# A change to a kernel

A Trainium2 kernel in Tile. Each change is traced through the code before it is run; then its result is given, and at the end why.

## The inputs

From the reference program:

~~~python
D_MODEL = 1024
BATCH = 1
SEQ = 1024
DEPTH = 1
MEM_LEN = 256
M_HEADS = 4
M_DQK = 128
M_DV = 256
CHUNK = 128
CONV_K = 4
D_HEADS = 8
D_HD = 64
D_DV = 2 * D_HD
Q_BLOCK = 128
C_HEADS = 4
C_DQK = 128
C_DV = 256
D_FF = 4 * D_MODEL
N_BRANCH = 3
EPS = 1e-6
M_QK_W = M_HEADS * M_DQK
M_V_W = M_HEADS * M_DV
D_Q_W = D_HEADS * 2 * D_HD
D_V_W = D_HEADS * D_DV
C_Q_W = C_HEADS * C_DQK
C_V_W = C_HEADS * C_DV
IN_SPLIT_SIZES = (M_QK_W, M_QK_W, M_V_W, M_HEADS, M_HEADS, M_V_W, D_Q_W, D_Q_W, D_V_W, C_Q_W)
IN_COLS = sum(IN_SPLIT_SIZES)
kernel_name = 'hybrid_mlstm_diffattn_memxattn_block'
_drawn_inputs = setup_inputs
def setup_inputs(seed: int = 0) -> dict:
    key = jax.random.key(seed)
    ks = iter(jax.random.split(key, 40))
    def nrm(shape, scale):
        return scale * jax.random.normal(next(ks), shape, jnp.float32)
    def gain(shape):
        return 1.0 + nrm(shape, 0.02)
    L = DEPTH
    return {
        'x': nrm((BATCH, SEQ, D_MODEL), 1.0),
        'mem': nrm((BATCH, MEM_LEN, D_MODEL), 1.0),
        'norm_mix_g': gain((L, D_MODEL)),
        'w_in': nrm((L, D_MODEL, IN_COLS), D_MODEL ** -0.5),
        'b_igate': nrm((L, M_HEADS), 0.1),
        'b_fgate': jnp.linspace(3.0, 6.0, M_HEADS, dtype=jnp.float32)[None, :] + nrm((L, M_HEADS), 0.1),
        'conv_w': nrm((L, CONV_K, 2 * M_QK_W), CONV_K ** -0.5),
        'conv_b': nrm((L, 2 * M_QK_W), 0.02),
        'm_norm_g': gain((L, M_V_W)),
        'dq_norm_g': gain((L, D_HD)),
        'dk_norm_g': gain((L, D_HD)),
        'lam_q1': nrm((L, D_HD), 0.1),
        'lam_k1': nrm((L, D_HD), 0.1),
        'lam_q2': nrm((L, D_HD), 0.1),
        'lam_k2': nrm((L, D_HD), 0.1),
        'subln_g': gain((L, D_DV)),
        'cq_norm_g': gain((L, C_DQK)),
        'ck_norm_g': gain((L, C_DQK)),
        'mem_norm_g': gain((L, D_MODEL)),
        'w_mem_kv': nrm((L, D_MODEL, C_Q_W + C_V_W), D_MODEL ** -0.5),
        'w_gate': nrm((L, D_MODEL, N_BRANCH * D_MODEL), D_MODEL ** -0.5),
        'b_gate': nrm((L, N_BRANCH * D_MODEL), 0.02),
        'w_proj_m': nrm((L, M_V_W, D_MODEL), M_V_W ** -0.5),
        'w_proj_d': nrm((L, D_V_W, D_MODEL), D_V_W ** -0.5),
        'w_proj_c': nrm((L, C_V_W, D_MODEL), C_V_W ** -0.5),
        'w_out': nrm((L, D_MODEL, D_MODEL), D_MODEL ** -0.5),
        'norm_mlp_g': gain((L, D_MODEL)),
        'w_up': nrm((L, D_MODEL, D_FF), D_MODEL ** -0.5),
        'w_down': nrm((L, D_FF, D_MODEL), D_FF ** -0.5),
    }
def setup_inputs(seed=0):
    import zlib
    import numpy as np
    out = dict(_drawn_inputs(seed))
    spreads = {}
    factors = {'norm_mix_g': 2.979,
     'b_igate': 64.0,
     'conv_b': 61.391,
     'm_norm_g': 46.861,
     'dq_norm_g': 6.212,
     'dk_norm_g': 6.11,
     'lam_k2': 3.673,
     'subln_g': 34.201,
     'cq_norm_g': 8.0,
     'ck_norm_g': 8.0,
     'mem_norm_g': 8.0,
     'b_gate': 8.0,
     'norm_mlp_g': 8.98}
    for name, (base, spread) in spreads.items():
        noise = np.random.default_rng([zlib.crc32(name.encode()), seed]).standard_normal(out[name].shape)
        drawn = base * np.exp(spread * noise) if base else spread * noise
        out[name] = __import__('jax').numpy.asarray(drawn.astype(out[name].dtype))
    for name, factor in factors.items():
        out[name] = (out[name] * factor).astype(out[name].dtype)
    return out
~~~

## The kernel

This version passes the check below. Parts that the changes do not touch are left out, as marked.

~~~python
import math
from contextlib import ExitStack, contextmanager
import numpy as np
import concourse.bass as bass
import concourse.tile as tile
from concourse import mybir
from concourse.masks import make_identity
F32 = mybir.dt.float32
F32R = mybir.dt.float32r
AF = mybir.ActivationFunctionType
ALU = mybir.AluOpType
AX = mybir.AxisListType
PSUM = bass.MemoryType.PSUM
P = 128
D = 1024
S = 1024
NT = 8
NK = 8
EPS = 1e-6
# ... lines 20 to 28 left out
    def tile(self, shape, dt, tag, name):
        return self.pools[int(tag[-1])].tile(shape, dt, tag=tag, name=name)
# ... lines 31 to 33 left out
    def tile(self, *a, **k):
        self.i += 1
        return self.pools[self.i % len(self.pools)].tile(*a, **k)
# ... lines 37 to 44 left out
class Layer:
    def __init__(self, tc, a, out):
        self.tc, self.nc, self.a, self.out = tc, tc.nc, a, out
        self.V, self.A = tc.nc.vector, tc.nc.scalar
        self.n = 0
    def name(self, s):
        self.n += 1
        return f"{s}_{self.n}"
# ... lines 53 to 72 left out
    def split(self, hi, lo, src, scale=None):
# ... lines 74 to 77 left out
        else:
            nc.scalar.activation(hi, src, AF.Copy, scale=scale)
            nc.vector.scalar_tensor_tensor(out=lo, in0=src, scalar=scale, in1=f32(hi), op0=ALU.mult, op1=ALU.subtract)
# ... lines 81 to 91 left out
    def rsqrt_mean(self, r, ss, width, n):
        g = self.nc.gpsimd
        g.tensor_scalar(r, ss, 1.0 / width, EPS, op0=ALU.mult, op1=ALU.add)
        g.tensor_tensor(out=r, in0=r, in1=self.mhalf[:, 0:n], op=ALU.pow)
# ... lines 96 to 137 left out
    def consts(self, tmp):
# ... lines 139 to 141 left out
        self.mhalf = cp.tile([P, 32], F32, name="mhalf")
        nc.gpsimd.memset(self.mhalf, -0.5)
# ... lines 144 to 159 left out
        nc.vector.scalar_tensor_tensor(
            out=d[:, 33:34], in0=v[:, R_CQ : R_CQ + 1], scalar=128.0**-0.5, in1=v[:, R_CK : R_CK + 1],
            op0=ALU.mult, op1=ALU.mult,
        )
        self.gc = d[:, 33:34]
        nc.vector.scalar_tensor_tensor(
            out=d[:, 34:35], in0=v[:, R_DQ : R_DQ + 1], scalar=64.0**-0.5, in1=v[:, R_DK : R_DK + 1],
            op0=ALU.mult, op1=ALU.mult,
# ... lines 168 to 180 left out
    def norm_rows(self, src, r1, scr):
        nc = self.nc
        nc.scalar.activation(scr, src, AF.Square, accum_out=r1)
        self.rsqrt_mean(r1, r1, D, 1)
        nc.vector.tensor_scalar_mul(src, src, r1)
    def mem_kv(self, pool, tmp, xs):
# ... lines 187 to 201 left out
        self.mv = pool.tile([P, 2, 2, D], F32R, name="mv")
# ... lines 203 to 210 left out
        for t in range(2):
# ... lines 212 to 214 left out
            scr = tmp.tile([P, D], F32, tag="sq", name=self.name("scr"))
# ... lines 216 to 218 left out
            self.rsqrt_mean(r4, r4, 128, 4)
            for h in range(4):
                nc.vector.tensor_scalar_mul(kr[:, h * P : (h + 1) * P], kr[:, h * P : (h + 1) * P], r4[:, h : h + 1])
            pt = self.tp_tile()
            for h in range(4):
                nc.tensor.transpose(pt[:, h * P : (h + 1) * P], kr[:, h * P : (h + 1) * P], self.ident)
            p4 = pt.rearrange("p (h t) -> p h t", h=4)
# ... lines 226 to 233 left out
    def phase_x(self, kv, tmp):
        nc, a = self.nc, self.a
        def load(src, tag):
            x = tmp.tile([P, D], F32, tag=tag, name=self.name(tag))
            nc.sync.dma_start(x, src)
            return x
        def norm(x):
            r = tmp.tile([P, 1], F32, tag="r1", name=self.name("r1"))
            scr = tmp.tile([P, D], F32, tag="sq", name=self.name("scr"))
# ... lines 243 to 248 left out
        xs = [load(a["x"][t * P : (t + 1) * P, :], "xk") for t in range(NT)]
# ... lines 250 to 267 left out
    def branch_c(self, pool):
        nc, a = self.nc, self.a
        V = nc.vector
# ... lines 271 to 273 left out
        def stream():
            for t in range(NT):
# ... lines 276 to 287 left out
                self.rsqrt_mean(r4, r4, 128, 4)
# ... lines 289 to 293 left out
        def turn(t):
            pt = self.tp_tile()
            for h in range(4):
                self.transpose(pt[:, h * P : (h + 1) * P], Q[t][0][:, h * P : (h + 1) * P])
            qT = pool.tile([P, 2, 512], F32R, tag="cqT", name=self.name("cqT"))
            self.split(qT[:, 0], qT[:, 1], pt, self.gc)
            Q[t].append(qT)
        def scores(t):
# ... lines 302 to 310 left out
            V.scalar_tensor_tensor(out=mx[:, 4:8], in0=mx[:, 0:4], scalar=-1.0, in1=r4, op0=ALU.mult, op1=ALU.mult)
            pe = pool.tile([P, D], F32, tag="cpe", name=self.name("cpe"))
# ... lines 313 to 323 left out
        def ptr(hf, h, j):
            pt = self.tp_tile()
            for i in range(4):
                c = h * 256 + j * P
                self.transpose(pt[:, i * P : (i + 1) * P], pr[hf * 4 + i][:, c : c + P])
            t = pool.tile([P, 2, 512], F32R, tag="cpT", name=self.name("cpT"))
            self.split(t[:, 0], t[:, 1], pt)
# ... lines 331 to 346 left out
        add = lambda p, f, *x: items.append((p, lambda: f(*x)))
        for t in range(NT):
# ... lines 349 to 413 left out
    def m_gates(self, pool, gi, gf):
        nc = self.nc
        V = nc.vector
# ... lines 417 to 431 left out
        V.tensor_scalar(s, w, 1.0 / 15, 1.0 / 13, op0=ALU.mult, op1=ALU.add)
# ... lines 433 to 435 left out
        V.scalar_tensor_tensor(out=s, in0=s, scalar=2.0, in1=u, op0=ALU.mult, op1=ALU.mult)
        V.scalar_tensor_tensor(out=s, in0=f_, scalar=0.0, in1=s, op0=ALU.min, op1=ALU.subtract)
        V.memset(z, 0.0)
        V.tensor_tensor_scan(b, s, z, 0.0, op0=ALU.add, op1=ALU.add)
        V.tensor_sub(aa, i_, b)
        V.tensor_tensor_scan(ca, aa, aa, NEG, op0=ALU.max, op1=ALU.max)
# ... lines 442 to 484 left out
    def branch_m(self, pool, gp, tail):
        nc, a = self.nc, self.a
        V, G = nc.vector, nc.gpsimd
# ... lines 488 to 497 left out
        wqk, wv, wo = ({} for _ in range(3))
# ... lines 499 to 539 left out
        def conv(hd, hf, j, ps):
# ... lines 541 to 551 left out
            V.tensor_scalar(
                c, x[:, 3:515], cw(3), self.vec[:, R_CB + ft : R_CB + ft + 1], op0=ALU.mult, op1=ALU.add
            )
            for q in range(3):
                V.scalar_tensor_tensor(out=c, in0=x[:, q : q + 512], scalar=cw(q), in1=c, op0=ALU.mult, op1=ALU.add)
            th = pool.tile([P, 512], F32, tag="cth", name=self.name("cth"))
            nc.scalar.activation(th, c, AF.Tanh, scale=0.5)
            V.scalar_tensor_tensor(out=c, in0=th, scalar=1.0, in1=c, op0=ALU.add, op1=ALU.mult)
# ... lines 560 to 578 left out
        def krows(hd, hf):
            h = H[hd, hf]
            k_ = h["cv"][1]
            pt = self.tp_tile()
            for i in range(4):
                self.transpose(pt[:, i * P : (i + 1) * P], k_[:, i * P : (i + 1) * P])
            ks = pool.tile([P, 2, 512], F32R, tag="ks", name=self.name("ks"))
            for i in range(4):
                s = slice(i * P, (i + 1) * P)
                r = W + hf * 16 + hd + i * 4
                self.split(ks[:, 0, s], ks[:, 1, s], pt[:, s], self.gcol[:, r : r + 1])
# ... lines 590 to 606 left out
        def scores(hd, hf):
            h = H[hd, hf]
            qh, kh, ngb = h[0], h[1], h["ngb"]
            st = self.tp_tile()
            for i in range(4):
                s = slice(i * P, (i + 1) * P)
                self.mm3(st[:, s], (kh[:, 0, s], kh[:, 1, s]), (qh[:, 0, s], qh[:, 1, s]), True, True)
            V.tensor_mul(ngb, ngb, st)
# ... lines 615 to 617 left out
        def chunk(hd, hf, i):
# ... lines 619 to 629 left out
            C, Ch = H.get("C"), H.get("Ch")
            if t < NT - 1:
# ... lines 632 to 635 left out
            if t < NT - 1:
# ... lines 637 to 639 left out
                else:
                    V.scalar_tensor_tensor(
                        out=Cn, in0=C, scalar=self.decay[:, r : r + 1], in1=up, op0=ALU.mult, op1=ALU.add
# ... lines 643 to 653 left out
            if i == 3:
                self.rsqrt_mean(ss[:, 4:8], ss[:, 0:4], 256, 4)
        def final(hd, hf, m):
# ... lines 657 to 664 left out
            pt = self.tp_tile()
            for i in range(4):
                self.transpose(pt[:, i * P : (i + 1) * P], hS[:, i, m * P : (m + 1) * P])
            V.scalar_tensor_tensor(out=tho, in0=tho, scalar=1.0, in1=pt, op0=ALU.add, op1=ALU.mult)
# ... lines 669 to 677 left out
        def stream():
            for t in range(NT):
# ... lines 680 to 701 left out
        add = lambda p, f, *x: items.append((p, lambda: f(*x)))
# ... lines 703 to 723 left out
        for n in range(8):
# ... lines 725 to 727 left out
            kt, st, ch, fi = (9, 2, 14, 34) if n == 0 else (-2, 2, 7, 33) if n == 1 else (-16, -8, 3, 29)
            if n >= 1:
                add(e + kt - 6, inter, hd, hf)
                add(e + st - 4, decays, hd, hf)
            else:
                add(e + 9, inter, hd, hf)
                add(e + 9, decays, hd, hf)
                st = 10
            add(e + kt, krows, hd, hf)
            add(e + st, scores, hd, hf)
# ... lines 738 to 764 left out
    def d_gemm(self, pool, kv):
        nc = self.nc
        V, A = self.V, self.A
        self.after, self.prep = [], []
        def turns(raws, rr, vh):
# ... lines 770 to 772 left out
            def turn(c):
                pt = self.other_tile()
                for i in range(4):
                    self.transpose(pt[:, i * P : (i + 1) * P], raws[i][:, c].rearrange("p a d -> p (a d)"))
                return pt
            def q_(c):
                lo = slice(64 - c * 64, 128 - c * 64)
                pt = turn(c)
                A.activation(qT[:, c], pt, AF.Copy, scale=self.gd)
                V.scalar_tensor_tensor(
                    out=qT[lo, c], in0=pt[lo], scalar=self.gd[lo], in1=f32(qT[lo, c]), op0=ALU.mult, op1=ALU.subtract
# ... lines 784 to 788 left out
            def k_(c):
                pt = turn(2 + c)
                A.copy(kd[:, c], pt)
                V.tensor_sub(kl[:, c], pt, f32(kd[:, c]))
# ... lines 793 to 795 left out
            return [(lambda: q_(0), none), (lambda: q_(1), scale), (lambda: k_(0), none), (lambda: k_(1), none)]
        def evict(ps, i, raws, vh, rr):
# ... lines 798 to 805 left out
            def rest():
                V.tensor_reduce(rr[:, i], scr.rearrange("p (a d) -> p a d", a=4), axis=AX.X, op=ALU.add)
                if i == 3:
                    rl = rr.rearrange("p a b -> p (a b)")
                    self.rsqrt_mean(rl, rl, 64, 16)
# ... lines 811 to 826 left out
    def branch_d(self, pool, dw):
        nc = self.nc
        self.pinned = True
        V, A = self.V, self.A = InOrder(self.tc, nc.vector), InOrder(self.tc, nc.scalar)
# ... lines 831 to 841 left out
        def ahead(tile):
            for _ in range((1, 1, 1, 1, 1, 1, 0, 2)[tile % 8]):
# ... lines 844 to 846 left out
                elif len(self.dw.get(7, ())) == NK:
# ... lines 848 to 852 left out
        def scores(s, c):
# ... lines 854 to 857 left out
            if c == 0:
                info[s] = [
                    [pool.tile([P, D], F32, tag=f"dpe{q}", name=self.name("dpe")) for q in range(2)],
# ... lines 861 to 864 left out
            q_ = qT[:, c, i * P : (i + 1) * P]
            for h2 in range(hf + 1):
                w_ = 512 if h2 < hf else (i + 1) * P
                o = sc[:, h2 * 512 : h2 * 512 + w_]
                self.mm(o, q_, kv[hd * 2 + h2][1][:, c, 0:w_], start=True, stop=False)
                self.mm(o, q_, kv[hd * 2 + h2][2][:, c, 0:w_], start=False, stop=True)
            V.tensor_tensor_reduce(
                out=sc[:, 0:n], in0=sc[:, 0:n], in1=self.tmask[:, D - n : D], scale=1.0, scalar=-3.0e38,
                op0=ALU.add, op1=ALU.max, accum_out=t8[:, c : c + 1],
            )
            V.scalar_tensor_tensor(
                out=t8[:, 2 + c : 3 + c], in0=t8[:, c : c + 1], scalar=-1.0, in1=rr[:, i, c : c + 1],
                op0=ALU.mult, op1=ALU.mult,
# ... lines 878 to 884 left out
        def combine(s):
# ... lines 886 to 888 left out
            V.scalar_tensor_tensor(
                out=t8[:, 7:8], in0=t8[:, 7:8], scalar=t8[:, 4:5], in1=self.nlam, op0=ALU.mult, op1=ALU.mult
            )
            V.scalar_tensor_tensor(
                out=pe[0][:, 0:n], in0=pe[1][:, 0:n], scalar=t8[:, 7:8], in1=pe[0][:, 0:n], op0=ALU.mult, op1=ALU.add
            )
        def turn(s, h2):
            hf, i = divmod(s % 8, 4)
            nb = 4 if h2 < hf else i + 1
            pt = self.tp_tile()
            for j in range(nb):
                c0 = (h2 * 4 + j) * P
                self.transpose(pt[:, j * P : (j + 1) * P], info[s][0][0][:, c0 : c0 + P])
# ... lines 902 to 904 left out
            return (
                lambda: A.copy(aT[:, 0, 0:n], pt[:, 0:n]),
                lambda: V.tensor_sub(aT[:, 1, 0:n], pt[:, 0:n], f32(aT[:, 0, 0:n])),
            )
        def values(s):
# ... lines 910 to 928 left out
            V.scalar_tensor_tensor(
                out=o[:, i], in0=po[:, 128:256], scalar=t8[:, 6:7], in1=o[:, i], op0=ALU.mult, op1=ALU.add
            )
        def norm(hh, part):
            o = oS[hh]
            if part == 0:
# ... lines 935 to 937 left out
            if part == 1:
                so = pool.tile([P, 4], F32, tag="dso", name=self.name("dso"))
                V.tensor_reduce(so, sums[hh].rearrange("p (a d) -> p a d", a=4), axis=AX.X, op=ALU.add)
                self.rsqrt_mean(so, so, 128, 4)
                sums[hh] = so
            if part == 2:
                V.tensor_mul(o, o, sums[hh].unsqueeze(2).broadcast_to([P, 4, P]))
            if part == 3:
                pt = self.tp_tile()
                for i in range(4):
                    self.transpose(pt[:, i * P : (i + 1) * P], o[:, i])
                y = pool.tile([P, 512], F32, tag="y", name=self.name("yd"))
                A.activation(y, pt, AF.Copy, scale=self.gsub)
# ... lines 951 to 1013 left out
        self.V, self.A = nc.vector, nc.scalar
# ... lines 1015 to 1022 left out
    def mlp(self, one, gl, sp, rb, ssq, E):
        tc, nc, a = self.tc, self.nc, self.a
        V0, S0, A0, G0 = nc.vector, nc.sync, nc.scalar, nc.gpsimd
        V, S, A, G = (InOrder(tc, e) for e in (V0, S0, A0, G0))
        half = lambda d, f, hf: d[f, :, hf * 512 : (hf + 1) * 512]
        one_ = lambda n: E(name=n, bufs=1)
        xo2, xo3, acc0, wop1, xtp, xrp, xo0, xo1, wr0, wr1, wop2, top, wop3, ev, wr3, wr2 = (
            one_(n)
            for n in (
                "xo2", "xo3", "acc0", "wop1", "xtp", "xrp", "xo0", "xo1", "wr0", "wr1", "wop2", "top", "wop3", "ev",
                "wr3", "wr2",
            )
        )
        slots = (xo0, xo1, xo2, xo3)
        wrp, wop = Ring([wr0, wr1, wr2, wr3]), Ring([wop1, wop2, wop3])
        self.pinned = True
        mv = self.mm
        ups = [(0, (0, 1)), (1, (0, 1, 2, 3)), (0, (2, 3))] + [(u, (0, 1, 2, 3)) for u in range(2, 16)]
        srcs = [a["wup"][u][:, kp] for u, kps in ups for kp in kps]
        nup = len(srcs)
        srcs += [a["wdown"][g][:, q] for g, qs in self.PASSES for q in qs]
        raws, W = [], []
        def raw(S=S):
            n = len(raws)
            if n < len(srcs):
                r = wrp.tile([P, 8, P], F32, tag="wraw", name=self.name("wraw"))
                S.dma_start(r[:, 0:4], srcs[n])
                raws.append(r)
        def wsum(n, G=G):
            if n < len(srcs):
                r = raws[n]
                G.tensor_add(r[:, 4], r[:, 0], r[:, 3])
                G.tensor_sub(r[:, 5], r[:, 4], r[:, 1])
                G.tensor_sub(r[:, 6], r[:, 1], r[:, 0])
                G.tensor_sub(r[:, 7], r[:, 2], r[:, 5])
        def wsp(A=A, V=V):
            m = len(W)
            if m < len(srcs):
                wo = wop.tile([P, 7, 2, P], F32R, tag="wo", name=self.name("wo"))
                split(wo[:, :, 0], wo[:, :, 1], raws[m][:, 1:8], A, V)
                W.append(wo)
        def split(hi, lo, src, A=A, V=V):
            A.copy(hi, src)
            V.tensor_sub(lo, src, f32(hi))
        def sums(b, V=V, G=G):
            t = xtp.tile([P, 4, 512], F32, tag="xt", name=self.name("xts"))
            G.tensor_sub(t[:, 2], b[:, 2], b[:, 0])
            V.tensor_sub(t[:, 0], b[:, 0], b[:, 1])
            V.tensor_sub(t[:, 1], b[:, 2], t[:, 0])
            V.tensor_sub(t[:, 3], b[:, 3], t[:, 1])
            return t
        X = {}
        def up_x(kp, A=A, V=V, G=G):
            b = xrp.tile([P, 4, 512], F32, tag="xr", name=self.name("xr"))
            S0.dma_start(
                b.rearrange("p (k h) n -> p k (h n)", k=2), self.h2d[2 * kp : 2 * kp + 2].rearrange("k p n -> p k n")
            )
            xo = slots[kp].tile([P, 7, 2, 512], F32R, tag="xo", name=self.name("xo"))
            X[-1, kp] = [(xo[:, j, 0], xo[:, j, 1]) for j in range(7)]
            t = sums(b, V, G)
            return (
                lambda: split(xo[:, 0:3, 0], xo[:, 0:3, 1], b[:, 1:4], A, V),
                lambda: split(xo[:, 3:7, 0], xo[:, 3:7, 1], t, A, V),
            )
        parts = {}
        def down_load(q):
            if q == 0:
                pools = [(gl[0], "gl", 0, 1), (gl[1], "gl", 1, 1), (sp, "ssq", 2, 1), (top, "top", 3, 4)]
            else:
                pools = [(slots[(q - 1) % 4], "xo", 0, 7)]
            parts[q] = []
            for p_, tag, i, n in pools:
                t = p_.tile([P, n, 2, 512], F32R, tag=tag, name=self.name("xd"))
                for c0 in range(0, n, 4):
                    c1 = min(c0 + 4, n)
                    S.dma_start(f32(t[:, c0:c1, 1]), self.rd[q, :, i + c0 : i + c1])
                parts[q] += [t[:, c0 : min(c0 + 2, n)] for c0 in range(0, n, 2)]
            X[1, q] = [(t[:, j, 0], t[:, j, 1]) for t in parts[q] for j in range(t.shape[1])]
        def down_split(q):
            t = parts[q].pop(0)
            split(t[:, :, 0], t[:, :, 1], f32(t[:, :, 1]))
        todo = {}
        def at(n, f):
            todo.setdefault(n, []).append(f)
        n0 = {}
        m = nup
        for g, qs in self.PASSES:
            for q in qs:
                n0.setdefault(q, []).append(m)
                m += 1
        at(nup - 20, lambda: down_load(0))
# ... lines 1114 to 1123 stand in the diff
        def combine(ms, psum):
            m1, m2, m6, m7, m4, m5, m3 = ms
            u2, c11, u3, c21 = m1, m2, m7, m4
            if psum:
                u2, c11, u3, c21 = (tl(n) for n in ("u2", "c11", "u3", "c21"))
                A.copy(u2, m1)
            V.tensor_add(c11, u2, m2)
            V.tensor_add(u2, u2, m6)
            V.tensor_add(u3, u2, m7)
            V.tensor_add(c21, u3, m4)
            yield u2, c11, u3, c21
            V.tensor_add(u3, u3, m5)
            V.tensor_add(u2, u2, m5)
# ... lines 1137 to 1151 stand in the diff
            S.dma_start(self.rd[u, :, 3:7], hid.pop(u))
        tt = top.tile([P, 2704], F32, tag="top", name="pt_dg")
        dg = tt[:, 1536:2560].rearrange("p (t n) -> p t n", t=NT)
        ones = tt[:, 2560:2688]
        G0.memset(ones, 1.0)
        st = tt[:, 2688 : 2688 + NT]
        def rstd():
            bank = yield
            ps = self.pw.tile([P, 512], F32, tag=bank, name=self.name("px"))
# ... lines 1161 to 1167 stand in the diff
            for hf in range(2):
                bank = yield
                ps = self.pw.tile([P, 512], F32, tag=bank, name=self.name("px"))
                for i in range(4):
                    self.mm(ps[:, i * P : (i + 1) * P], ones, dg[:, hf * 4 + i], start=True, stop=True)
                A.copy(rb[:, hf * 512 : (hf + 1) * 512], ps)
            yield
        rs = rstd()
        next(rs)
        un = (A0, V0, G0)
        for m in range(3):
            raw(S0)
            wsum(m, G0)
            if m < 2:
                wsp(A0, V0)
        for kp in range(2):
            for f in up_x(kp, *un):
                f()
        raw(S0)
        wsum(3, G0)
        raw(S0)
        late = list(up_x(2, *un))
        for i in range(2):
            at(i, lambda: late.pop(0)())
        at(2, lambda: late.extend(up_x(3)))
        for i in range(2):
# ... lines 1194 to 1203 stand in the diff
                if f:
                    S.dma_start(f, x)
        def acc_tiles(g):
            if g == 0:
                t = [acc0.tile([P, 512], F32, name=f"acc{i}") for i in range(8)]
                accs["x"] = t.pop()
            if g == 1:
                t = [tl(n) for n in ("u2", "c11", "u3", "c21")]
                r = one.tile([P, D], F32, tag="rb2", name="acc_rb")
                t += [r[:, 0:512], r[:, 512:], accs["x"]]
            if g == 2:
                x = xrp.tile([P, 4, 512], F32, tag="xr", name="acc_xr")
                y = xtp.tile([P, 4, 512], F32, tag="xt", name="acc_xt")
                t = [y[:, i] for i in range(4)] + [x[:, i] for i in range(3)]
            if g == 3:
                t = []
                for p_, tag in ((gl[0], "gl"), (gl[1], "gl"), (sp, "ssq")):
                    x = p_.tile([P, 2, 512], F32, tag=tag, name=self.name("acc_y"))
                    t += [x[:, 0], x[:, 1]]
                t.append(top.tile([P, 512], F32, tag="top", name="acc_t"))
            accs[g] = t
            for j, f, hf in ((1, 0, 1), (6, 0, 0), (4, 1, 1), (5, 1, 0)):
                S.dma_start(t[j], half(self.x1d, 2 * g + f, hf))
        runs = [(u, kps, -1) for u, kps in ups] + [(g, qs, 1) for g, qs in self.PASSES]
        last = len(runs) - 1
        n = -1
        seen = {}
        for r, (u, kps, ph) in enumerate(runs):
            bank = lambda j: f"p{(7 * r + j + 4) % 8}"
            ps = [self.pw.tile([P, 512], F32, tag=bank(j), name=self.name(f"p{j}")) for j in range(7)]
            for run in (kps[0:1], kps[1:2], kps[2:4]) if r == last else [(q,) for q in kps]:
                n += len(run)
                for j, (l, x) in enumerate(self.PROD):
# ... lines 1237 to 1261 stand in the diff
                    for t, m in zip(part, ps):
                        V.tensor_add(t, t, m)
                    h = combine(part, False)
                    c0 = []
                    at(n + 1, lambda h=h: c0.extend(next(h)))
                    at(n + 2, lambda h=h: next(h))
                    at(n + 3, lambda: squares(0, c0))
                    at(n + 4, lambda: sums_up(0))
                    at(n + 5, lambda: store(0))
                else:
# ... lines 1272 to 1284 stand in the diff
            g = u
            seen[g] = seen.get(g, 0) + 1
            a1, a2, a6, a7, a4, a5, a3 = A_ = accs[g]
            add = V.tensor_add
# ... lines 1289 to 1301 stand in the diff
            if r == last:
                m1, m2, m6, m7, m4, m5, m3 = ps
                A.copy(a1, m1)
                add(a2, a2, m2)
                add(a2, a2, a1)
                o(0, 1, a2)
                add(a1, a1, m6)
                add(a6, a6, a1)
                add(a1, a1, m7)
                add(a4, a4, a1)
                add(a4, a4, m4)
                o(1, 1, a4)
                add(a7, a7, a1)
                add(a7, a7, m5)
                o(1, 0, a7)
                add(a6, a6, m5)
                add(a6, a6, m3)
                o(0, 0, a6)
            elif fin or (g == 3 and seen[g] == 3):
                o = lambda f, hf: half(self.out, 2 * g + f, hf) if fin else None
                ends += [
                    (o(0, 1), a2, a1), (None, a6, a1), (None, a7, a6), (o(1, 1), a4, a7), (o(1, 0), a7, a5),
                    (None, a6, a5), (o(0, 0), a6, a3),
                ]
        assert not todo and not ends, todo
        self.pinned = False
    def k_tiles(self, pool, rawp, src):
        out = []
        for k in range(NK):
            raw = rawp.tile([P, D], F32, tag="kraw", name=self.name("kraw"))
            self.nc.sync.dma_start(raw, src[k])
            t = pool.tile([P, 2, D], F32R, tag="kt", name=self.name("kt"))
            self.split(t[:, 0], t[:, 1], raw)
            out.append(t)
        return out
    def group(self, w, x, use, outer):
        q4 = [(m, hf) for m in range(2) for hf in range(2)]
        def step(ps, m, hf, k):
            c = slice(m * P, (m + 1) * P)
            self.mm3(ps, (w[k][0][:, c], w[k][1][:, c]), (x(k, 0, hf), x(k, 1, hf)), k == 0, k == NK - 1)
        if outer:
            ps = [self.mm_tile() for _ in q4]
            for k in range(NK):
                for p, (m, hf) in zip(ps, q4):
                    step(p, m, hf, k)
            for p, (m, hf) in zip(ps, q4):
                use(m, hf, p)
        else:
            for m, hf in q4:
                p = self.mm_tile()
                for k in range(NK):
                    step(p, m, hf, k)
                use(m, hf, p)
    def tail(self):
        tc, nc, a = self.tc, self.nc, self.a
        V, G = nc.vector, nc.gpsimd
        half = lambda d, f, hf: d[f, :, hf * 512 : (hf + 1) * 512]
        cut = lambda t, i, hf: t[:, i, hf * 512 : (hf + 1) * 512]
        def fetch(d, f, hf):
            t = self.gl.tile([P, 512], F32, tag="gl", name=self.name("gl"))
            nc.sync.dma_start(t, half(d, f, hf))
            return t
        c9 = ExitStack()
        with ExitStack() as c0:
            E = lambda *x, **k: c0.enter_context(tc.tile_pool(*x, **k))
            one = E(name="tone", bufs=1)
            rb = one.tile([P, D], F32, tag="rb2", name="rb2")
            sp = E(name="ssq", bufs=1)
            ssq = sp.tile([P, D], F32, tag="ssq", name="ssq")
            gl = [E(name=f"gl{i}", bufs=1) for i in range(2)]
            self.gl = Ring(gl)
            with ExitStack() as c1:
                E = lambda *x, **k: c1.enter_context(tc.tile_pool(*x, **k))
                self.pmm, self.kmm, self.nmm = Banks(E, "pmm2"), 8, 3
                if True:
                    mtp = E(name="mtp", bufs=1)
                    mlp = E(name="mlp", bufs=16)
                    op = E(name="op", bufs=2)
                    hole = E(name="hole", bufs=1).tile([P, 7 * 256], F32, name="hole")
                    V.memset(hole[:, 0:1], 0.0)
# ... lines 1382 to 1387 left out
                    for bi, b in enumerate((2, 0, 1)):
                        ys = self.k_tiles(ysp, rawp, self.yd[b])
                        for g in range(4):
                            def merge(m, hf, ps):
# ... lines 1392 to 1396 left out
                                V.scalar_tensor_tensor(out=o, in0=t, scalar=1.0, in1=ps, op0=ALU.add, op1=ALU.mult)
                                if bi == 1:
                                    G.tensor_add(mg[ft, hf], mg[ft, hf], t)
# ... lines 1400 to 1405 left out
                    for g in range(4):
                        def res(m, hf, ps):
# ... lines 1408 to 1410 left out
                            V.scalar_tensor_tensor(out=x, in0=ps, scalar=0.5, in1=x, op0=ALU.mult, op1=ALU.add)
                            nc.sync.dma_start(half(self.x1d, f, hf), x)
                            if f == 0:
                                nc.scalar.activation(ssq[:, s], x, AF.Square)
                            else:
                                q = op.tile([P, 512], F32, tag="sq", name=self.name("sq"))
                                nc.scalar.activation(q, x, AF.Square)
                                G.tensor_add(ssq[:, s], ssq[:, s], q)
# ... lines 1419 to 1424 left out
            self.mlp(one, gl, sp, rb, ssq, lambda *x, **k: c9.enter_context(tc.tile_pool(*x, **k)))
            c9.close()
    def run(self):
        tc, nc = self.tc, self.nc
        with ExitStack() as ctx:
            E = lambda *x, **k: ctx.enter_context(tc.tile_pool(*x, **k))
# ... lines 1431 to 1446 left out
            self.yd = [dt(f"y{b}", (8, P, D)) for b in range(3)]
            self.gdr = dt("gates", (24, P, D))
            self.x1d = dt("x1_d", (8, P, D))
            self.h2d = dt("h2_d", (8, P, D))
            self.rd = dt("r_d", (16, P, 7, 512))
            with ExitStack() as c1:
# ... lines 1453 to 1458 left out
                with ExitStack() as c2:
# ... lines 1460 to 1463 left out
                    with tc.tile_pool(name="ptmp", bufs=1) as tmp0, tc.tile_pool(name="ptmp2", bufs=2) as tmp, tc.tile_pool(name="ptmp8", bufs=8) as tmp8:
                        class T:
                            def tile(_, shape, dt, tag, name):
                                p = tmp8 if tag == "xk" else tmp if tag in ("mx", "sq", "r1", "r4") else tmp0
                                return p.tile(shape, dt, tag=tag, name=name)
                        self.phase_x(kv, T())
                    self.gates = self.gate_steps((1, 1, 1, 3, 6))
                    with tc.tile_pool(name="pc", bufs=2) as pc, tc.tile_pool(name="pc1", bufs=1) as pc1, tc.tile_pool(name="pc3", bufs=3) as pc3, tc.tile_pool(name="pc4", bufs=6) as pc4, tc.tile_pool(name="wpc", bufs=8) as self.gwp, tc.tile_pool(name="rpc", bufs=2) as self.grp:
                        class T2:
                            def tile(_, shape, dt, tag, name):
                                p = {"cpe": pc4, "cpT": pc3, "cscr": pc1, "gt": pc1, "cqT": pc1}.get(tag, pc)
                                return p.tile(shape, dt, tag=tag, name=name)
# ... lines 1476 to 1479 left out
                        def tile(_, shape, dt, tag, name):
                            p = pm3 if tag == "pre" else pm if tag in ("tho", "cv", "Ch", "C", "hss", "den") else pm1
                            return p.tile(shape, dt, tag=tag, name=name)
                    self.gpool, self.gwp, self.grp = T3(), self.wp, self.rp
                    self.branch_m(T3(), gm, 1)
                with self.rings(("rpg", 2), ("ptm", 1), ("wpg", 14)) as (self.rp, ptm, self.wp):
# ... lines 1486 to 1493 left out
                    with tc.tile_pool(name="pd", bufs=2) as pd, tc.tile_pool(name="pd3", bufs=3) as pd3, tc.tile_pool(name="pdm", bufs=1) as pdm, tc.tile_pool(name="pd5", bufs=7) as pd5, tc.tile_pool(name="pdv", bufs=5) as pdv, tc.tile_pool(name="pdv2", bufs=17) as pdv2, tc.tile_pool(name="pd4", bufs=4) as pd4:
                        self.tmask = ptm.tile([P, D], F32, name="tmask")
                        nc.gpsimd.memset(self.tmask, 0.0)
                        nc.gpsimd.affine_select(
                            out=self.tmask[:, D - P : D], in_=self.tmask[:, D - P : D], pattern=[[-1, P]],
# ... lines 1499 to 1501 left out
                            def tile(_, shape, dt, tag, name):
                                tag = "dscr2" if tag == "gt" else tag
                                p = pd5 if tag == "draw" else pdv if tag == "drr" else pdv2 if tag == "dv" else pd4 if tag in ("dk", "dkl") else pdm if tag == "dpe1" else pd3 if tag in ("daT", "dst") else pdm if tag in ("dscr", "dscr2", "y") else pd
                                return p.tile(shape, dt, tag=tag, name=name)
# ... lines 1506 to 1551 left out
def kernel(**inputs):
# ... lines 1553 to 1565 left out
    return np.ascontiguousarray(r.results[0]["out_0"].reshape(D, S).T).reshape(1, S, D)
~~~

## The check

Each version is built for the chip and then run in the instruction-level simulator with its race detector on. The run must end, and the outputs must be finite and agree with the reference within bounds. A version can fail by a data race, a semaphore race, a deadlock, NaN or inf, wrong values, a read of memory that it has not written, or a refusal by the build. The simulator fills memory that was never written with NaN and refuses most reads of bytes that still belong to an earlier tile. Tile gives a tile its slot at its first write; tiles of one tag take their slots in the order in which the code first writes them, while other ready work may be reordered; a deadlock over slots is found when the kernel is built.

## Change 1, to the kernel above

~~~diff
--- before.py
+++ after.py
@@ -1114,10 +1114,10 @@
         for i in (15, 15, 14, 11, 10):
             at(nup - i, lambda: down_split(0))
         for q in range(1, 16):
-            at(nup - 5 + q if q < 5 else n0[q - 4][-1], lambda q=q: down_load(q))
+            at(nup + (-4, -3, 2, 5)[q - 1] if q < 5 else n0[q - 4][-1], lambda q=q: down_load(q))
             for i in (3, 2, 2, 2) if q == 1 else (4, 3, 2, 2):
                 at(n0[q][0] - i, lambda q=q: down_split(q))
-        for g, i in ((0, -8), (1, 1), (2, 4), (3, 8)):
+        for g, i in ((0, -24), (1, 1), (2, 4), (3, 7)):
             at(nup + i, lambda g=g: acc_tiles(g))
         def tl(n):
             return ev.tile([P, 512], F32, tag=n, name=self.name(n))
@@ -1137,15 +1137,20 @@
             V.tensor_add(u2, u2, m3)
             yield None
         hid = {}
-        def squares(u, cs):
-            b = hid[u] = xrp.tile([P, 4, 512], F32, tag="xr", name=self.name("rq"))
-            for i in (1, 3, 2, 0):
+        def relu(cs, ii):
+            for i in ii:
                 hf = i % 2
                 V.scalar_tensor_tensor(
                     out=cs[i], in0=cs[i], scalar=0.0, in1=rb[:, hf * 512 : (hf + 1) * 512], op0=ALU.max, op1=ALU.mult
                 )
+        def sq(u, cs):
+            b = hid[u] = xrp.tile([P, 4, 512], F32, tag="xr", name=self.name("rq"))
+            for i in (1, 3, 2, 0):
                 A.activation(b[:, i], cs[i], AF.Square)
             A.dma_start(self.rd[u, :, 0:3], b[:, 1:4])
+        def squares(u, cs):
+            relu(cs, (1, 3, 2, 0))
+            sq(u, cs)
         def sums_up(u, V=V):
             hid[u] = sums(hid[u], V)
         def store(u):
@@ -1161,7 +1166,8 @@
             for t in range(NT):
                 self.mm(ps[:, t : t + 1], ssq[:, t * P : (t + 1) * P], ones[:, 0:1], start=True, stop=True)
             V.tensor_copy(st, ps[:, 0:NT])
-            self.rsqrt_mean(st, st, D, NT)
+            G.tensor_scalar(st, st, 1.0 / D, EPS, op0=ALU.mult, op1=ALU.add)
+            G.tensor_tensor(out=st, in0=st, in1=self.mhalf[:, 0:NT], op=ALU.pow)
             bank = yield
             for t in range(NT):
                 V.tensor_scalar_mul(dg[:, t], self.ident, st[:, t : t + 1])
@@ -1194,10 +1200,7 @@
             at(2 + i, lambda: late.pop(0)())
         accs, ends = {}, []
         def fold(n):
-            if n >= nup + 57:
-                k = n - nup - 54 + (n >= nup + 60) - (n == nup + 58)
-            else:
-                k = 2
+            k = {57: 3, 58: 3, 59: 3, 60: 1, 61: 20}.get(n - nup, 2)
             for _ in range(min(k, len(ends))):
                 f, x, y = ends.pop(0)
                 V.tensor_add(x, x, y)
@@ -1237,25 +1240,27 @@
                     for i, q in enumerate(run):
                         w = W[n - len(run) + 1 + i]
                         self.mm3(ps[j], (w[:, l, 0], w[:, l, 1]), X[ph, q][x], q == kps[0], q == kps[-1])
-                    if (r, q, j) in ((0, 1, 1), (1, 1, 6), (1, 2, 6), (1, 3, 3)):
+                    if (r, q, j) in ((1, 1, 0), (1, 2, 0), (1, 2, 5), (1, 3, 1)):
                         rs.send(bank(7))
                 for i in range(len(run)):
                     m = n - len(run) + 1 + i
                     wsp()
                     raw()
                     wsum(m + 4)
+                if n == nup + 60:
+                    fold(n)
+                    wsp()
                 if run[-1] != kps[-1]:
                     for f in todo.pop(n, []):
                         f()
-                    if n > nup:
+                    if n > nup and n != nup + 60:
                         fold(n)
             if ph < 0:
                 if r == 0:
-                    part = [tt[:, i * 512 : (i + 1) * 512] for i in range(3)] + [
-                        g_.tile([P, 512], F32, tag="gl", name=self.name("pt")) for g_ in gl
-                    ]
-                    q_ = sp.tile([P, D], F32, tag="ssq", name="pt5")
-                    part += [q_[:, 0:512], q_[:, 512:]]
+                    part = [tt[:, i * 512 : (i + 1) * 512] for i in range(3)]
+                    for g_ in gl:
+                        q_ = g_.tile([P, D], F32, tag="gl", name=self.name("pt"))
+                        part += [q_[:, 0:512], q_[:, 512:]]
                     for t, m in zip(part, ps):
                         A.copy(t, m)
                 elif r == 2:
@@ -1272,13 +1277,18 @@
                     h = combine(ps, True)
                     cs = next(h)
                     next(h)
-                    k = 1 if r in (1, 3) or u == 15 else 0
-                    if k:
+                    k = 1 if r in (1, 3) else 0
+                    if r == 1:
+                        at(n + 1, lambda cs=cs: relu(cs, (1, 3, 2, 0)))
+                        at(n + 2, lambda u=u, cs=cs: sq(u, cs))
+                    elif k:
                         at(n + 1, lambda u=u, cs=cs: squares(u, cs))
+                    elif u < 15:
+                        squares(u, cs)
                     else:
-                        squares(u, cs)
-                    at(n + 1 + k, lambda u=u: sums_up(u, G if u == 15 else V))
-                    at(n + 2 + k, lambda u=u: store(u))
+                        k = 2
+                    at(n + 1 + k, lambda u=u: sums_up(u))
+                    at(n + (2 if u == 15 else 1) + 1 + (k if u < 15 else 0), lambda u=u: store(u))
                 for f in todo.pop(n, []):
                     f()
                 continue
@@ -1289,13 +1299,17 @@
             o = lambda f, hf, t: S.dma_start(half(self.out, 2 * g + f, hf), t)
             fin = seen[g] == (5, 5, 5, 4)[g]
             if r < last:
-                if seen[g] == 1:
-                    V.tensor_sub(a3, a3, a5)
                 for j in range(7):
+                    if seen[g] == 1 and j == 4:
+                        V.tensor_sub(a3, a3, a5)
                     if seen[g] == 1 and j in (0, 2, 3):
                         A.copy(A_[j], ps[j])
                     else:
                         add(A_[j], A_[j], ps[j])
+                    if n == nup + 1 and j in (1, 5):
+                        relu(cs, (1, 3) if j == 1 else (2, 0))
+                if n == nup + 1:
+                    sq(15, cs)
             for f in todo.pop(n, []):
                 f()
             fold(n)
~~~

### Trace

1. The hunks in diff order:
   - Hunk 1: `down_load(1..4)` moves from n = nup-4..nup-1 to nup-4, nup-3, nup+2, nup+5 (slots xo0..xo3). `acc_tiles(0)` moves from nup-8 to nup-24, and `acc_tiles(3)` from nup+8 to nup+7 (tags gl, ssq, top).
   - Hunk 2: `squares` is divided into `relu` (V, reads rb) and `sq` (tag xr, A, DMA to `rd`).
   - Hunk 3: `rsqrt_mean` becomes two calls on the ordered `G`.
   - Hunk 4: `fold` gets a table of counts.
   - Hunk 5: the four `rs.send` points move, and n = nup+60 gets an explicit fold ahead of the todo list in place of the inner one, and gains a `wsp`.
   - Hunk 5 also places four of run 0's partials in two [P,1024] gl tiles; the ssq tile `pt5` goes.
   - Hunk 6: u = 1 splits its relu and sq, u = 15 defers both, and sums/store times change.
   - Hunk 7: `a3 -= a5` moves to j = 4, and relu/sq of u = 15 go into a down run.

2. Numbers. `ups` gives 2+4+2+14*4 = 64, so nup = 64. Run 0 is n = 0,1; run 1 is 2..5; run 2 is 6,7; u = 2 is 8..11; u = 15 is 60..63. The down phase is n = 64..127. `PASSES` is in a left-out line. `seen` must reach 5,5,5,4, and the last run is cut as 1+1+2, so it has n = 124, 125, 126-127.

3. The rstd generator has four receiving yields: sums, dg, and two for rb. The new points (1,1,0), (1,2,0), (1,2,5), (1,3,1) are four and are met in that order. `bank(7)` in run 1 is (7+7+4)%8 = 2. Run 1 holds banks 3,4,5,6,7,0,1, so p2 is free of its groups. Run 0's j = 6 used (6+4)%8 = 2, and its `A.copy(t, m)` comes at the end of n = 1, before the first px at n = 3. Run 2 starts with bank 18%8 = 2; its first write follows the fourth send and its A.copy to rb. No slot wait points forward.

4. Is rb complete before its first reader? Its two halves are written at n = 4 (j = 5) and n = 5 (j = 1). The first relu is now `at(n + 1, ...)` with n = 5, so at 6. It closes there.

5. Does the later first send lose ssq? Its reader moves from n = 1 to n = 3. The old `pt5` took that slot at the end of n = 1 and would have blocked it, but it is removed. The next ssq tile is `down_load(0)` at 44.

6. `G.tensor_scalar(st, st, 1.0 / D, EPS, ...)` and the pow have the operands of `rsqrt_mean(st, st, D, NT)`. All are in SBUF, and `mhalf[:, 0:8]` lies within 32 columns filled with -0.5. The sums reach st through `V.tensor_copy` from PSUM, so GpSimd never reads PSUM, which the Trainium skill's PSUM page forbids. On the G queue the pow at n = 3 waits only for earlier work. The InOrder class is left out; it already forwards several methods for V and G.

7. Partials of run 0: three slices of tt (columns 0:1536), then 2+2 halves of gl tiles, seven in all as needed. dg starts at 1536, so there is no overlap. Does the gl tag grow? `down_load` already puts [P,1,2,512], 4096 bytes, there, so no. Their last uses are in combine and `squares(0, c0)`, at n = 10 at the latest; the next gl tile is at 44.

8. u = 1, n = 5: relu at 6; at 7 the list holds sq then sums_up (appended in that order, so `hid[1]` exists); store at 5+2+1 = 8. The xr slot was last read at 2, by the sums and the first split of `up_x(3)`, and u = 0 takes it at 10. The ev tags are next written at n = 11. xt is written at 7, stored at 8, reused at 11. This holds.

9. u = 15, n = 63: k = 2, sums_up at 66, store at 63+2+1+0 = 66, appended in that order. `hid[15]` must exist by 66. It is set by `sq(15, cs)` at the end of a down run with n = 65, which needs the first pass to have two qs.
   - The printed constants fit: `acc_tiles(1)` at 65, `acc_tiles(2)` at 68, and g = 3 formerly receiving its tiles at 72 while `accs[g]` is read before that todo list.
   - Two, two, two, then four gives runs 64-65, 66-67, 68-69, 70-73. Counts 2,2,4,4,4 for three groups and 4,4,4,4 for the last give 64 and the required 5,5,5,4.

10. At n = 65, relu handles (1,3) at j = 1 and (2,0) at j = 5, so all four `cs` are covered. `cs` is still u = 15's, since no down run assigns it. Does `acc_tiles(1)`, which takes rb2 and u2..c21, overwrite them first? It runs in the todo list after the j loop and after `sq`, so each last read precedes the new first write. Tile's slot waits then point backward.

11. xr and xt: sq writes xr at 65; sums writes xt at 66 and the store reads it at 66. `acc_tiles(2)` takes both at 68. `rd[15]` is complete at 66, and `down_load(15)` comes at the last use of q = 11, far later.

12. `down_load(3)` at 66 and (4) at 69: xo2 and xo3 were last read by u = 15 at n = 62 and 63. Are splits after loads? With the layout of step 9, q = 2 first appears at 72 and q = 3 at 73, so its first split is at 69. q = 4 first appears at 80, giving 76. Loads 1 and 2 come at 60 and 61, after the matmuls of kp 0 and 1. Closed under that layout.

13. `acc_tiles(3)` at 71 replaces q = 0's gl, ssq and top tiles. With the layout of step 9, the last reader of q = 0 is g = 3's first run, at n = 70. In that layout `accs[3]` is first read at 73. A start at 72 would put the first writes of `acc_tiles(3)` ahead of the last read of q = 0, but it would need a different pass shape than step 9's. `acc_tiles(0)` at 40 writes only its own pool, and `x1d` was written before mlp began.

14. `a3 -= a5`: indices 6 and 5 of `A_`. At j = 4 neither has been added to, since their adds are at j = 5 and 6. Same value.

15. Extra wsp at n = 124: two W at start plus one per n gives 127 after the regular call; the extra makes index 127. `raws[127]` was loaded, and `wsum(127)` ran at m = 123. Its slot belongs to W[124] (127-3), whose matmuls were issued earlier at n = 124. Later calls find m = 128 and do nothing.

16. fold: 3,3,3 at 57..59, then 1 at 60. That call is explicit, and the inner one is excluded. Then 20 at 61, where the inner branch calls it as 125 is not the run's end. A queue of seven entries from n = 123 plus small leftovers empties there. g = 3's pending sums therefore finish before `A.copy(a1, m1)` at 127, and `assert not todo and not ends` holds.

17. No fault follows from the printed lines. The riskiest new access is relu/sq of u = 15 at n = 65 against the reuse of rb2 and the ev tags; it closes because `for f in todo.pop(n, [])` comes after `sq(15, cs)`. What remains is the unseen `PASSES`, whose inferred shape suits every constant. The forecast is a pass.

Verdict before the run: it passes the check (chance of passing: 88 in 100).

### Result

The version passed the check. It also gave the right result on a Trainium2 chip.

## Why change 1 passed

A near version deadlocked:

~~~text
DeadlockException: Deadlock detected!
Tile pt5_15676 (needed by I-15682, InstTensorCopy from kernel.py::43) is waiting for a slot of tag 'ssq' of pool 'ssq' (bufs=1); all of that tag's slots are held by ssq_13054.
Tile wo_2492_15766 (needed by I-15767, InstTensorCopy from kernel.py::43) is waiting for a slot of tag 'wo' of pool 'wop3' (bufs=1); all of that tag's slots are held by wo_2473_15633.
Tile wraw_2496_15815 (needed by I-15816, InstDMACopy from kernel.py::43) is waiting for a slot of tag 'wraw' of pool 'wr1' (bufs=1); all of that tag's slots are held by wraw_2474_15636.
[cut]
~~~

From that version to this one:

~~~diff
--- before.py
+++ after.py
@@ -1258,9 +1258,8 @@
             if ph < 0:
                 if r == 0:
-                    part = [tt[:, i * 512 : (i + 1) * 512] for i in range(3)] + [
-                        g_.tile([P, 512], F32, tag="gl", name=self.name("pt")) for g_ in gl
-                    ]
-                    q_ = sp.tile([P, D], F32, tag="ssq", name="pt5")
-                    part += [q_[:, 0:512], q_[:, 512:]]
+                    part = [tt[:, i * 512 : (i + 1) * 512] for i in range(3)]
+                    for g_ in gl:
+                        q_ = g_.tile([P, D], F32, tag="gl", name=self.name("pt"))
+                        part += [q_[:, 0:512], q_[:, 512:]]
                     for t, m in zip(part, ps):
                         A.copy(t, m)
~~~

The fragile place is the `ssq` tile, in a pool with `bufs=1`. Its reader, `self.mm(ps[:, t : t + 1], ssq[...], ones[:, 0:1], ...)`, moved from send `(0, 1, 1)` at n = 1 to `(1, 1, 0)` at n = 3. At the end of n = 1 the partial products are evicted. The near version there still took `q_ = sp.tile([P, D], F32, tag="ssq", name="pt5")`.

Its message names that pair: `pt5_15676` waits for the slot held by `ssq_13054`. The first reader now comes two n later, and its bank, `bank(7)` in run 1, is p2. Run 0's j = 6 product also sits in p2, and its copy goes into the second half of `pt5`. So the copy waits for the ssq reader, and the reader waits for the copy. The stuck `wo` and `wraw` tiles are likely followers on the pinned order.

The passing version puts four partials in two `g_.tile([P, D], F32, tag="gl", ...)` tiles. Those slots owe nothing to a later read, and `down_load(0)` wants them only at n = 44. In the kernel before the change `pt5` was safe because the ssq sums were issued at n = 1, j = 1, ahead of the copies. The rule, one slot freed only after its last reader, comes from the code's `bufs=1` and the message.

The trace in hindsight. The forecast was right. Step 5 decided it: it found the reader moved "from n = 1 to n = 3" and that `pt5` "would have blocked it". Step 3 supplied the bank half, p2 evicted before the first px; step 7 placed the new tiles. 

Steps 9, 12, 13 and 16 rest on a guessed `PASSES`, and step 6 on the left-out `InOrder`. The pass shows that the real layout lets `hid[15]`, `accs[3]` and the fold queue come in time; it does not confirm the guessed run lengths. Step 17 ranked the reuse of rb2 above the ssq slot, though the near version broke at the slot.

To carry over. When a read of a tile in a `bufs=1` pool is moved later in a pinned order, list every tile of that tag first written between the old and the new place, and check whether the moved read, or anything pinned ahead of it, needs a bank that such a write must empty.
